# A change to a kernel

A Trainium2 kernel in raw Bass for eight cores. Each change is traced through the code before it is run; then its result is given, and at the end why.

## The inputs

From the reference program:

~~~python
D_MODEL = 1024
BATCH = 8
SEQ = 2048
DEPTH = 2
Q_BLOCK = 128
A_HEADS = 8
A_HEAD_DIM = D_MODEL // 16
A_WIDTH = A_HEADS * A_HEAD_DIM
POOL_WINDOWS = (2, 4, 8, 16)
POOL_GROUPS = len(POOL_WINDOWS)
POOL_WIDTH = D_MODEL // 4
POOL_GROUP_DIM = POOL_WIDTH // POOL_GROUPS
CONV_WIDTH = D_MODEL // 4
CONV_K = 3
N_BRANCH = 3
MIX_WIDTH = A_WIDTH + POOL_WIDTH + CONV_WIDTH
D_FF = 4 * D_MODEL
RMS_EPS = 1e-6
NEG_INF = -1e30
IN_COLS = 3 * A_WIDTH + A_HEADS + POOL_WIDTH + 3 * CONV_WIDTH + N_BRANCH * D_MODEL
def setup_inputs(seed: int = 0) -> dict:
    key = jax.random.key(seed)
    ks = jax.random.split(key, 20)
    def nrm(k, shape, std):
        return jax.random.normal(k, shape, jnp.float32) * std
    d = D_MODEL
    branch_row_scale = jnp.concatenate([
        jnp.full((A_WIDTH,), A_WIDTH ** -0.5, jnp.float32),
        jnp.full((POOL_WIDTH,), POOL_WIDTH ** -0.5, jnp.float32),
        jnp.full((CONV_WIDTH,), CONV_WIDTH ** -0.5, jnp.float32)])
    return {
        'x': nrm(ks[0], (BATCH, SEQ, d), 1.0),
        'c': nrm(ks[1], (BATCH, d), 1.0),
        'w_ada': nrm(ks[2], (DEPTH, d, 6 * d), 0.5 * d ** -0.5),
        'b_ada': nrm(ks[3], (DEPTH, 6 * d), 0.02),
        'g_mix_pre': 1.0 + nrm(ks[4], (DEPTH, d), 0.05),
        'g_mix_post': 1.0 + nrm(ks[5], (DEPTH, d), 0.05),
        'g_ff_pre': 1.0 + nrm(ks[6], (DEPTH, d), 0.05),
        'g_ff_post': 1.0 + nrm(ks[7], (DEPTH, d), 0.05),
        'w_in': nrm(ks[8], (DEPTH, d, IN_COLS), d ** -0.5),
        'b_f': 3.0 + nrm(ks[9], (DEPTH, A_HEADS), 0.1),
        'w_pool': nrm(ks[10], (DEPTH, POOL_GROUPS, POOL_GROUP_DIM, POOL_GROUP_DIM), POOL_GROUP_DIM ** -0.5),
        'pool_scale': 1.0 + nrm(ks[11], (DEPTH, POOL_WIDTH), 0.1),
        'conv_w': nrm(ks[12], (DEPTH, CONV_K, CONV_WIDTH), CONV_K ** -0.5),
        'w_branch': nrm(ks[13], (DEPTH, MIX_WIDTH, d), 1.0) * branch_row_scale[None, :, None],
        'w_out': nrm(ks[14], (DEPTH, d, d), d ** -0.5),
        'w_ff1': nrm(ks[15], (DEPTH, d, D_FF), d ** -0.5),
        'w_ff2': nrm(ks[16], (DEPTH, D_FF, d), D_FF ** -0.5),
    }
~~~

## The kernel

This version passes the check below. Parts that the changes do not touch are left out, as marked.

~~~python
import numpy as np
from contextlib import ExitStack
import concourse.bass as bass
import concourse.mybir as mybir
from concourse.bass_utils import run_bass_kernel_spmd
F32 = mybir.dt.float32
BF16 = mybir.dt.bfloat16
AF = mybir.ActivationFunctionType
ALU = mybir.AluOpType
D = 1024
S = 2048
KD = 8
TT = 512
NT = 4
# ... lines 15 to 27 left out
K1 = 1024
BR_RANGE = ((0, 4), (4, 6), (6, 8))
P2_COLS = (C_CH, C_CC, C_CB, C_PU)
class Sig:
    def __init__(self, sem):
        self.sem = sem
        self.n = 0
        self.at = {}
        self.counting = True
    def mark(self, key, by=1):
        self.n += by
        if self.counting:
            self.at[key] = self.n
        return by
    def __getitem__(self, key):
        return self.at.get(key, 1) if self.counting else self.at[key]
    def start(self):
        self.n = 0
        self.counting = False
class Idle:
    def wait_ge(self, sem, value):
        return self
    def then_inc(self, sem, by):
        return self
# ... lines 52 to 55 left out
class Banks:
# ... lines 57 to 69 left out
    def at(self, key):
        return self.bank.get(key, 0)
    def filled(self, key):
        return self.full[self.bank.get(key, 0)], self.number.get(key, 1)
    def released(self, key):
        return self.free[self.bank.get(key, 0)], self.number.get(key, 1)
    def release(self, key):
        return self.free[self.bank.get(key, 0)]
# ... lines 78 to 81 left out
MODS = [(0, g) for g in range(4, 12)] + [(1, g) for g in range(12)]
# ... lines 83 to 101 left out
    for i, item in enumerate(items):
# ... lines 103 to 106 left out
def fill_plan(l):
    quota, ends = [], []
    for part, gs in enumerate(((0,), (1,), (2, 3))):
# ... lines 110 to 112 left out
        done, at, left = 0, 0, list(items)
# ... lines 114 to 176 left out
def build_nc():
    nc = bass.Bass("TRN2", target_bir_lowering=False, dynamic_dma_scratch_size=8192)
    xT_d = nc.dram_tensor("xT", [NT, 128, KD, TT], F32, kind="ExternalInput").ap()
# ... lines 180 to 191 left out
    xff_d = nc.dram_tensor("xff", [NT, 128, KD, TT], F32, kind="Internal").ap()
    with ExitStack() as st:
        def sb(name, shape, dt):
            return st.enter_context(nc.sbuf_tensor(name, shape, dt))
        def sem(name):
            return st.enter_context(nc.semaphore(name))
        H = sb("H", [128, NT, KD, TT], BF16)
        Y = sb("Y", [128, 16 * K1], BF16)
        X = sb("X", [128, 16 * K1], BF16)
        M = sb("M", [128, 32 * K1], BF16)
# ... lines 202 to 221 left out
        xr = sb("xr", [128, 2, TT], F32)
        ry = sb("ry", [128, 2, TT], F32)
        rx = sb("rx", [128, 2, TT], F32)
        sqy = sb("sqy", [128, 3, TT], BF16)
        sqx = sb("sqx", [128, KD, TT], BF16)
        ps = [st.enter_context(nc.psum_tensor("ps%d" % i, [128, TT], F32)) for i in range(8)]
        def view(region, lo, nbytes, dt):
            piece = region[:, lo // 2:(lo + nbytes) // 2]
            return piece.bitcast(F32) if dt is F32 else piece
        ysl = view(Y, 0, 32 * K1, F32).rearrange("p (i k t) -> p i k t", i=2, k=KD)
        chs = view(Y, 0, 4 * K1, F32).rearrange("p (i t) -> p i t", i=2)
        cbs = view(Y, 4 * K1, 4 * K1, F32).rearrange("p (i t) -> p i t", i=2)
        us = view(Y, 8 * K1, 2 * 2056, F32).rearrange("p (i t) -> p i t", i=2)
        w2s = view(Y, 8 * K1 + 4112, 2112, F32)
        pbf0 = view(Y, 8 * K1 + 4112 + 2112, 1024, BF16)
        gsl = view(Y, 0, 8 * K1, F32).rearrange("p (i t) -> p i t", i=4)
        accs = view(Y, 8 * K1, 4 * K1, F32).rearrange("p (i t) -> p i t", i=2)
        prods = view(Y, 12 * K1, 4 * K1, F32).rearrange("p (i t) -> p i t", i=2)
        brBC = view(Y, 16 * K1, 16 * K1, BF16).rearrange("p (t c n) -> p t c n", t=NT, c=4)
        xsl = view(X, 0, 32 * K1, F32).rearrange("p (i k t) -> p i k t", i=2, k=KD)
        pus = view(X, 0, 2 * 2112, F32).rearrange("p (i t) -> p i t", i=2)
        w1s = view(X, 4224, 2112, F32)
        pbf1 = view(X, 6336, 1024, BF16)
        pbf = (pbf0, pbf1)
# ... lines 246 to 252 stand in the diff
        relus = (bias_sb[:].rearrange("p g h j -> p (g h j)"),
                 sqy[:, 0:2, :].rearrange("p n t -> p (n t)").bitcast(F32))
        def aT(kc, tl):
            at = (16 + 2 * kc, 2 * (kc - 16), 2 * kc)[0 if kc < 16 else 1 if kc < 24 else 2]
            return view(M, (at + tl) * K1, K1, BF16)
        def x_of(l, what, t):
            if what == "mix" and t >= 2:
                return mx2 if t == 2 else mx3
            if what == "p1" and l == 0 and t >= 2:
                return ysl[:, t - 2, :, :]
# ... lines 263 to 271 stand in the diff
            return ring[:, s, :].rearrange("p (k n) -> p k n", k=32)
        banks = Banks([sem("bank%d_full" % i) for i in range(8)], [sem("bank%d_free" % i) for i in range(8)])
        x_in = [Sig(sem("x%d_in" % t)) for t in range(NT)]
        x_start = [[Sig(sem("x%d_start%d" % (t, h))) for h in range(2)] for t in range(NT)]
        x_out = [Sig(sem("x%d_out" % t)) for t in range(NT)]
        cons_in = Sig(sem("cons_in"))
        c_in = Sig(sem("c_in"))
        vec_in = [Sig(sem("vec%d_in" % l)) for l in range(DEPTH)]
        ident_in = Sig(sem("ident_in"))
        mneg_in = Sig(sem("mneg_in"))
        wpool_in = [Sig(sem("wpool%d_in" % i)) for i in range(8)]
# ... lines 283 to 295 stand in the diff
        mod_ready = Sig(sem("mod_ready"))
        xr_ready = Sig(sem("xr_ready"))
        yr_ready = Sig(sem("yr_ready"))
        x_ready = Sig(sem("x_ready"))
# ... lines 300 to 318 stand in the diff
        def y_of(what, t):
            return ysl[:, t % 2, :, :]
        def tables(l):
            if l < 0:
# ... lines 323 to 326 left out
            return tuple({key: at for key, at in table.items()
                          if key[0] != "p1" and key not in (("ff", 2), ("ff", 3), ("f4", 2), ("f4", 3))}
                         for table in every)
        def tensor_program(e):
            turn = [0]
            def open_bank(key, b):
# ... lines 333 to 335 left out
                return ps[b], banks.full[b]
# ... lines 337 to 344 left out
                    e.wait_ge(ring_in[n % RING].sem, ring_in[n % RING][n])
                return n % RING
            def modulation(l, g):
                if l == 0 and g < 4:
# ... lines 349 to 355 stand in the diff
                    for k in range(KD):
                        mm = e.matmul(out[:, jj:jj + 1], lhsT=w[:, k, jj * 128:(jj + 1) * 128],
                                      rhs=sc_bf[:, k:k + 1], start=k == 0, stop=k == KD - 1)
                        if (jj, k) == (3, KD - 1):
                            mm.then_inc(full, 1)
                        if k % 2 == 1:
                            yield
            def x_stats(nl, what, t):
                out, full = open_bank(("st", nl, what, t), 6 if what == "p1" else 7)
                for k in range(KD):
                    e.wait_ge(sqx_ready.sem, sqx_ready[nl, what, t, k])
                    mm = e.matmul(out[:], lhsT=ones_bf[:], rhs=sqx[:, k, :], start=k == 0, stop=k == KD - 1)
                mm.then_inc(full, 1)
            def y_stats(l, what, t, k):
                b = 6 + (t % 2 if what == "f4" else 0)
                if k == 0:
                    open_bank(("st", l, what, t), b)
                e.wait_ge(sqy_ready.sem, sqy_ready[l, what, t, k])
                n = sqy_ready.at.get((l, what, t, k), 1) - 1
                mm = e.matmul(ps[b][:], lhsT=ones_bf[:], rhs=sqy[:, n % 3, :], start=k == 0, stop=k == KD - 1)
                if k < KD - 1:
                    mm.then_inc(sqy_read.sem, sqy_read.mark((l, what, t, k)))
                else:
                    mm.then_inc(banks.full[b], 1)
            def v_unit(l, t, i, pick, fbank):
                if i == 0:
                    if t == 0:
                        e.wait_ge(wf_in.sem, wf_in[l])
                    e.wait_ge(h_ready.sem, h_ready[l, "p1", t, KD - 1])
# ... lines 385 to 387 left out
                for k in range(KD):
# ... lines 389 to 392 left out
                    mf = e.matmul(ps[fbank][:, i * 8:(i + 1) * 8], lhsT=lhs, rhs=wf_bf[:, k, :],
# ... lines 394 to 406 left out
            def qk_unit(l, what, t, c, pick):
                s = ring_slot((what, l))
                out, full = pick((what, l, t, c))
                for k in range(KD):
                    mm = e.matmul(out[:], lhsT=k8(s)[:, k, c * 128:(c + 1) * 128], rhs=H[:, t, k, :],
                                  start=k == 0, stop=k == KD - 1)
                    if k == KD - 1:
                        mm.then_inc(full, 1)
                    yield
            def p2_unit(l, c, t, n, pick):
                s = ring_slot(("p2", l, c))
                out, full = pick(("p2", l, c, t, n))
                for k in range(KD):
                    mm = e.matmul(out[:], lhsT=k8(s)[:, k, n * 128:(n + 1) * 128], rhs=H[:, t, k, :],
                                  start=k == 0, stop=k == KD - 1)
                    if k == KD - 1:
                        mm.then_inc(full, 1)
                    yield
            def pool_unit(l, c, t):
# ... lines 426 to 429 left out
                e.wait_ge(mean_ready.sem, mean_ready[l, c, t])
                e.matmul(out[:], lhsT=wpool_bf[:, l * 2 + c, :], rhs=pbf[t % 2], start=True, stop=True).then_inc(full, 1)
                yield
            def filling(l):
# ... lines 434 to 436 left out
                for part in range(3):
                    for item in fill_items(l, part):
                        what, t = item[0], item[1]
                        if what == "v":
                            yield from v_unit(l, t, item[2], pick, 7)
                        elif what == "cum":
                            yield from cum_unit(l, t, 7)
                        elif what in ("k", "q"):
                            yield from qk_unit(l, what, t, item[2], pick)
                        elif what == "p2":
                            yield from p2_unit(l, t, item[2], item[3], pick)
                        elif what == "pool":
                            yield from pool_unit(l, t, item[2])
                        else:
                            yield from modulation(*MODS[t])
            def logits(l, n):
                g, h, j = STEPS[n]
                out, full = open_bank(("s", l, n), n % 3)
                if h == 0 and j == 0:
                    for c in (2, 3):
                        e.wait_ge(*banks.released(("q", l, g, c)))
# ... lines 458 to 468 stand in the diff
            def mix_values(l, n):
                g, h, j = STEPS[n]
                off = max(0, j * 128 - g * TT)
                b = 3 + h % 2
                if j == 0:
                    open_bank(("o", l, g, h), b)
                    if n == 0:
                        e.wait_ge(vones_ready.sem, vones_ready[l])
                e.wait_ge(*banks.released(("s", l, n)))
                mm = e.matmul(ps[b][:, off:TT], lhsT=V_sb[:, j, h // 2, h % 2 * 64:h % 2 * 64 + 128],
                              rhs=PT[:, n % 8, off:TT], start=j == 0, stop=j == 4 * g + 3)
                if j == 4 * g + 3:
                    mm.then_inc(banks.full[b], 1)
# ... lines 482 to 494 left out
            def gates(l, c):
                s = ring_slot(("p4", l, c))
                for t in range(NT):
                    for b in range(3):
                        out, full = next_bank(("g", l, c, t, b), 8)
                        for k in range(KD):
                            mm = e.matmul(out[:], lhsT=k8(s)[:, k, b * 128:(b + 1) * 128], rhs=H[:, t, k, :],
                                          start=k == 0, stop=k == KD - 1)
                        mm.then_inc(full, 1)
# ... lines 504 to 509 left out
                        if c == 0 and b == 1:
                            e.wait_ge(*banks.released(("pool", l, 1, t)))
                            e.wait_ge(conv_ready.sem, conv_ready[l, 1, t, "conv"])
                        k0, k1 = BR_RANGE[b]
                        for k in range(k0, k1):
                            src = qT[:, t, k, :] if k < 4 else brBC[:, t, k - 4, :]
                            mm = e.matmul(out[:], lhsT=k8(s)[:, k, 384:512], rhs=src, start=k == k0, stop=k == k1 - 1)
                        mm.then_inc(full, 1)
            def out_unit(l, t, c):
                s = ring_slot(("p5", l, c // 4))
                out, full = next_bank(("y", l, t, c), 6)
                if c == 0:
                    e.wait_ge(merged_ready.sem, merged_ready[l, KD - 1, t])
                for k in range(KD):
                    mm = e.matmul(out[:], lhsT=k8(s)[:, k, c % 4 * 128:(c % 4 + 1) * 128], rhs=merged[:, t, k, :],
                                  start=k == 0, stop=k == KD - 1)
                mm.then_inc(full, 1)
            def ff1_unit(l, hf, i):
# ... lines 528 to 532 left out
                for k in range(KD):
                    mm = e.matmul(out[:], lhsT=k8(s)[:, k, cc * 128:(cc + 1) * 128], rhs=H[:, hf * 2 + tl, k, :],
                                  start=k == 0, stop=k == KD - 1)
                mm.then_inc(full, 1)
            def ff2_unit(l, hf, i):
# ... lines 538 to 542 left out
                for kc in range(32):
                    mm = e.matmul(out[:], lhsT=k32(s)[:, kc, :], rhs=aT(kc, tl), start=kc == 0, stop=kc == 31)
# ... lines 545 to 590 left out
        def scalar_program(e):
            last_x_stats = [None]
            squared_y = []
            def square_x(nl, what, t, k):
                src = x_of(nl, "mix" if what == "f1" else "p1", t)
# ... lines 596 to 600 left out
                    e.wait_ge(x_ready.sem, x_ready[nl, "mix", t, k])
                elif nl > 0:
                    e.wait_ge(x_ready.sem, x_ready[nl - 1, "ff", t, k])
# ... lines 604 to 620 left out
            def reciprocal_root(nl, what, t):
                y_side = what in ("mix", "f4")
                dst = (ry if y_side else rx)[:, t % 2, :]
                key = ("st", nl, what, t)
                e.wait_ge(*banks.filled(key))
                if y_side:
                    if what == "mix" and t >= 2:
                        e.wait_ge(x_ready.sem, x_ready[nl, "mix", t - 2, KD - 1])
                    elif what == "f4" and t < 2:
                        e.wait_ge(x_ready.sem, x_ready[nl, "mix", t + 2, KD - 1])
                    elif what == "f4":
                        e.wait_ge(x_ready.sem, x_ready[nl, "ff", t - 2, KD - 1])
                    elif nl > 0:
                        e.wait_ge(x_ready.sem, x_ready[nl - 1, "ff", t + 2, KD - 1])
                else:
                    if t >= 2:
                        e.wait_ge(xr_ready.sem, xr_ready[nl, what, t - 2, KD - 1])
                    elif what == "f1":
                        e.wait_ge(xr_ready.sem, xr_ready[nl, "p1", t + 2, KD - 1])
                    elif nl > 0:
                        e.wait_ge(xr_ready.sem, xr_ready[nl - 1, "f1", t + 2, KD - 1])
                if (nl, what, t) == (0, "p1", 0):
                    e.wait_ge(const_ready.sem, const_ready["eps"])
                e.activation(out=dst, in_=ps[banks.at(key)][:], func=AF.Ln, bias=eps_t[:], scale=1.0 / D).then_inc(
                    banks.release(key), 1)
                e.wait_ge(*banks.released(key))
                e.activation(out=dst, in_=dst, func=AF.Exp, scale=-0.5).then_inc(
                    rstd_ready.sem, rstd_ready.mark((nl, what, t)))
            def modulate(nl, what, t, k):
                sh0, col0 = (0, 0) if what == "p1" else (24, 16)
                if k == 0:
                    if what == "f1":
                        e.wait_ge(*banks.filled(("g", nl, KD - 1, NT - 1, 2)))
                    elif nl > 0:
                        e.wait_ge(*banks.filled(("f1", nl - 1, t // 2, 63)))
                e.wait_ge(xr_ready.sem, xr_ready[nl, what, t, k])
                e.activation(out=H[:, t, k, :], in_=xr[:, k % 2, :], func=AF.Identity,
                             bias=mod_sb[:, nl, sh0 + k:sh0 + k + 1],
                             scale=der[:, nl, col0 + k:col0 + k + 1]).then_inc(
                    h_ready.sem, h_ready.mark((nl, what, t, k)))
            def evict(key, out):
                e.wait_ge(*banks.filled(key))
                e.activation(out=out, in_=ps[banks.at(key)][:], func=AF.Copy).then_inc(banks.release(key), 1)
            def evict_v(l, t, i):
                key = ("v", l, t, i)
                e.wait_ge(*banks.filled(key))
                pv = ps[banks.at(key)][:].rearrange("p (a b c) -> p a b c", b=2, c=64)
                vs = V_sb[:, 4 * t + i, :, :].rearrange("p a (b c) -> p a b c", b=3)[:, :, 0:3:2, :]
                e.activation(out=vs, in_=pv, func=AF.Copy).then_inc(banks.release(key), 1)
# ... lines 670 to 672 left out
                    softplus_ready.sem, softplus_ready.mark((l, t, 0)))
                e.wait_ge(softplus_ready.sem, softplus_ready[l, t, 0])
                e.activation(out=sp_t[:], in_=sp_t[:], func=AF.Ln, bias=1.0).then_inc(
                    softplus_ready.sem, softplus_ready.mark((l, t, 1)))
            def qkv_unit(l, t, i):
# ... lines 678 to 691 stand in the diff
                e.activation(out=PT[:, n % 8, off:TT], in_=ps[n % 3][:, off:TT], func=AF.Exp,
                             bias=bias_sb[:, g, h, j:j + 1], scale=0.125).then_inc(banks.release(("s", l, n)), 1)
            def take_sums(l, g, h):
                pr = slice(h % 2 * 64, h % 2 * 64 + 64)
                lr = slice((1 - h % 2) * 64, (1 - h % 2) * 64 + 64)
# ... lines 697 to 700 left out
                elif g > 0:
                    e.wait_ge(att_ready.sem, att_ready[l, g - 1, h // 2 + 2])
                e.wait_ge(*banks.filled(key))
                e.activation(out=xr[pr, slot, :], in_=ps[banks.at(key)][lr, :], func=AF.Copy).then_inc(
                    sums_ready.sem, sums_ready.mark((l, g, h)))
                if g == 0:
                    e.activation(out=rx[pr, slot, :], in_=ps[banks.at(key)][pr, :], func=AF.Copy).then_inc(
                        banks.release(key), 1)
            def conv_pool(l, c, t, n):
# ... lines 710 to 712 left out
                if s == 0 and n == 0:
                    if l == 0:
                        e.wait_ge(xr_ready.sem, xr_ready[0, "p1", 3, KD - 1])
                    else:
                        e.wait_ge(x_ready.sem, x_ready[l - 1, "ff", 3, KD - 1])
                        e.wait_ge(x_out[2].sem, x_out[2][l - 1, "ff"])
                        e.wait_ge(xr_ready.sem, xr_ready[l, "p1", 3, KD - 1])
                if s >= 2:
                    p, q = divmod(s - 2, 4)
                    e.wait_ge(conv_ready.sem, conv_ready[l, p, q, "conv"])
                    if n == 3:
                        e.wait_ge(mean_ready.sem, mean_ready[l, p, q])
                        e.wait_ge(win_ready.sem, win_ready[l, (s - 1) // 4, (s - 1) % 4])
                dst = {0: chs[:, s % 2, :], 2: cbs[:, s % 2, :], 3: pus[:, s % 2, 16:528]}[n]
                evict(("p2", l, c, t, n), dst)
            def pooled(l, c, t):
                key = ("pool", l, c, t)
                e.wait_ge(*banks.filled(key))
                e.activation(out=brBC[:, t, c, :], in_=ps[banks.at(key)][:], func=AF.Identity,
                             scale=vec_sb[:, l, V_PSCALE + c:V_PSCALE + c + 1]).then_inc(banks.release(key), 1)
# ... lines 733 to 764 left out
                        e.wait_ge(x_ready.sem, x_ready[l, "mix", t - 2, c])
# ... lines 766 to 821 left out
        def vector_program(e):
            def modulation(l, g):
# ... lines 824 to 827 left out
                e.wait_ge(*banks.filled(key))
# ... lines 829 to 846 left out
            def multiply(nl, what, t, k):
                src = x_of(nl, "mix" if what == "f1" else "p1", t)
                if k == 0:
                    e.wait_ge(rstd_ready.sem, rstd_ready[nl, what, t])
                    if (nl, what, t) == (0, "p1", 0):
                        e.wait_ge(mod_ready.sem, mod_ready[0, 3])
                        e.wait_ge(*banks.released(("mod", 0, 1)))
                if products[k % 2]:
                    e.wait_ge(h_ready.sem, h_ready[products[k % 2]])
                products[k % 2] = (nl, what, t, k)
                e.tensor_tensor(out=xr[:, k % 2, :], in0=src[:, k, :], in1=rx[:, t % 2, :],
                                op=ALU.mult).then_inc(xr_ready.sem, xr_ready.mark((nl, what, t, k)))
            def residual(l, what, t, k):
                gcol0 = 8 if what == "mix" else 24
                yk, xk = y_of(what, t)[:, k, :], x_of(l, what, t)[:, k, :]
                if k == 0:
                    e.wait_ge(rstd_ready.sem, rstd_ready[l, "mix" if what == "mix" else "f4", t])
                    if what == "mix":
# ... lines 865 to 867 left out
                    if what == "mix" or t >= 2:
# ... lines 869 to 875 left out
            def evict(key, out):
                e.wait_ge(*banks.filled(key))
                e.tensor_copy(out=out, in_=ps[banks.at(key)][:]).then_inc(banks.release(key), 1)
            def evict_v(l, t, i):
                key = ("v", l, t, i)
                e.wait_ge(*banks.filled(key))
# ... lines 882 to 887 stand in the diff
                if t > 0:
                    e.wait_ge(*banks.filled(("cum", l, t - 1)))
                elif l > 0:
                    e.wait_ge(*banks.filled(("cum", l - 1, 3)))
                e.tensor_tensor(out=sp_t[:], in0=ps[banks.at(key)][:, 0:32], in1=vec_sb[:, l, V_BF:V_BF + 32],
                                op=ALU.add).then_inc(banks.release(key), 1)
            def attention_bias(l, t):
                key = ("cum", l, t)
                p = ps[banks.at(key)]
                if t == 0:
                    e.memset(pre[:, 0, :], 0.0).then_inc(bias_ready.sem, bias_ready.mark((l, "prefix", 0)))
                e.wait_ge(*banks.filled(key))
# ... lines 900 to 904 left out
                e.tensor_tensor(out=Gh[:, :, 4 * t:4 * t + 4].rearrange("p h j -> p j h"),
                                in0=p[:, 0:32].rearrange("p (j h) -> p j h", h=8),
                                in1=pre[:, 4 * t:4 * t + 4, :], op=ALU.add).then_inc(banks.release(key), 1)
# ... lines 908 to 915 left out
                e.tensor_tensor(out=bias_sb[:, t, :, 0:n], in0=Gh[:, :, 0:n],
                                in1=ctr[:, t, :].unsqueeze(2).broadcast_to([128, 8, n]), op=ALU.subtract).then_inc(
                    bias_ready.sem, bias_ready.mark((l, t)))
            def qkv_unit(l, t, i):
# ... lines 920 to 928 stand in the diff
                    attention_bias(l, t)
            def divide_pair(l, g, h):
                slot = h // 2 % 2
                key = ("o", l, g, h)
                if g == 1:
                    pr = slice(h % 2 * 64, h % 2 * 64 + 64)
                    e.wait_ge(sums_ready.sem, sums_ready[l, g, h])
                    e.tensor_copy(out=rx[pr, slot, :], in_=ps[banks.at(key)][pr, :]).then_inc(banks.release(key), 1)
# ... lines 937 to 940 left out
                e.reciprocal(out=xr[:, slot, :], in_=xr[:, slot, :]).then_inc(div_ready.sem, div_ready.mark((l, g, h)))
                e.wait_ge(div_ready.sem, div_ready[l, g, h])
                e.tensor_tensor(out=qT[:, g, h // 2, :], in0=rx[:, slot, :], in1=xr[:, slot, :], op=ALU.mult).then_inc(
                    att_ready.sem, att_ready.mark((l, g, h // 2)))
            def divide(l, g, h):
                pr = slice(h % 2 * 64, h % 2 * 64 + 64)
                lr = slice((1 - h % 2) * 64, (1 - h % 2) * 64 + 64)
                key = ("o", l, g, h)
                b = banks.at(key)
                e.wait_ge(*banks.filled(key))
                e.reciprocal(out=xr[lr, h % 2, :], in_=ps[b][lr, :]).then_inc(
                    div_ready.sem, div_ready.mark((l, g, h)))
                e.wait_ge(div_ready.sem, div_ready[l, g, h])
                e.tensor_tensor(out=qT[pr, g, h // 2, :], in0=ps[b][pr, :], in1=xr[lr, h % 2, :],
                                op=ALU.mult).then_inc(banks.release(key), 1)
            def convolve(l, c, t):
# ... lines 957 to 961 left out
                if t == 0:
                    e.memset(u[:, 0:2], 0.0).then_inc(conv_ready.sem, conv_ready.mark((l, c, t, "halo")))
                else:
                    e.tensor_copy(out=u[:, 0:2], in_=us[:, 1 - s % 2, 512:514]).then_inc(
                        conv_ready.sem, conv_ready.mark((l, c, t, "halo")))
                e.wait_ge(*banks.released(("p2", l, c, t, 0)))
                e.wait_ge(*banks.filled(key))
                e.tensor_tensor(out=u[:, 2:514], in0=ps[banks.at(key)][:], in1=ch, op=ALU.mult).then_inc(
                    banks.release(key), 1)
                e.wait_ge(conv_ready.sem, conv_ready[l, c, t, "halo"])
                e.wait_ge(*banks.released(key))
                e.tensor_scalar(out=ch, in0=u[:, 2:514], scalar1=cw(2), scalar2=None, op0=ALU.mult).then_inc(
                    conv_ready.sem, conv_ready.mark((l, c, t, "tap2")))
                e.wait_ge(conv_ready.sem, conv_ready[l, c, t, "tap2"])
                e.scalar_tensor_tensor(out=ch, in0=u[:, 0:512], scalar=cw(0), in1=ch, op0=ALU.mult,
                                       op1=ALU.add).then_inc(conv_ready.sem, conv_ready.mark((l, c, t, "tap0")))
                e.wait_ge(conv_ready.sem, conv_ready[l, c, t, "tap0"])
                e.scalar_tensor_tensor(out=ch, in0=u[:, 1:513], scalar=cw(1), in1=ch, op0=ALU.mult,
                                       op1=ALU.add).then_inc(conv_ready.sem, conv_ready.mark((l, c, t, "tap1")))
            def gate_conv(l, c, t):
                s = 4 * c + t
                e.wait_ge(conv_ready.sem, conv_ready[l, c, t, "tap1"])
                e.wait_ge(*banks.released(("p2", l, c, t, 2)))
                e.tensor_tensor(out=brBC[:, t, 2 + c, :], in0=chs[:, s % 2, :], in1=cbs[:, s % 2, :],
                                op=ALU.mult).then_inc(conv_ready.sem, conv_ready.mark((l, c, t, "conv")))
            def window_means(l, c, t):
# ... lines 988 to 991 left out
                lo, hi = slice(0, 64), slice(64, 128)
                if s >= 2:
                    p, q = divmod(s - 2, 4)
                    e.wait_ge(*banks.filled(("pool", l, p, q)))
# ... lines 996 to 998 left out
                for prs, sums in ((lo, w1s), (hi, w2s)):
                    e.scalar_tensor_tensor(out=pb[prs, :], in0=sums[prs, 16:528], scalar=invw[prs, :], in1=pu[prs, :],
                                           op0=ALU.mult, op1=ALU.subtract).then_inc(
                        mean_ready.sem, mean_ready.mark((l, c, t)))
                    if t == 0:
                        e.tensor_tensor(out=head16[prs, :], in0=sums[prs, 16:32], in1=invc[prs, :],
                                        op=ALU.mult).then_inc(
                            mean_ready.sem, mean_ready.mark((l, c, "head")))
                        e.wait_ge(mean_ready.sem, mean_ready.n)
                        e.tensor_tensor(out=pb[prs, 0:16], in0=head16[prs, :], in1=pu[prs, 0:16],
                                        op=ALU.subtract).then_inc(
                            mean_ready.sem, mean_ready.mark((l, c, t)))
            def attention(l):
                _, ends = PLAN[l]
                heads = {n + (3 if i < 16 else 1): i for i, n in HEAD_END.items()}
                for n in range(len(STEPS) + 4):
                    for item in ends[n] if n < len(STEPS) else ():
                        what = item[0]
                        if what == "v":
                            evict_v(l, item[1], item[2])
                            if item[2] == 3:
# ... lines 1020 to 1027 stand in the diff
                            if i == 1:
                                convolve(l, c, t)
                                if s > 0:
                                    window_means(l, (s - 1) // 4, (s - 1) % 4)
                            elif i == 2:
                                gate_conv(l, c, t)
                            elif i == 3 and s == 7:
                                window_means(l, c, t)
                        elif what == "mod":
                            modulation(*MODS[item[1]])
# ... lines 1038 to 1043 left out
            def gates(l, c):
                for t in range(NT):
                    acc = accs[:, t % 2, :]
                    for b in range(3):
# ... lines 1048 to 1051 left out
                        e.wait_ge(*banks.filled(key))
                        e.tensor_tensor(out=out, in0=ps[banks.at(key)][:], in1=gsl[:, i % 4, :], op=ALU.mult).then_inc(
                            banks.release(key), 1)
# ... lines 1055 to 1057 left out
                        if b == 1:
                            e.wait_ge(*banks.released(("b", l, c, t, 0)))
                            e.tensor_tensor(out=acc, in0=acc, in1=out, op=ALU.add).then_inc(
                                term_ready.sem, term_ready.mark((l, c, t)))
                        else:
                            e.wait_ge(term_ready.sem, term_ready[l, c, t])
                            e.tensor_tensor(out=merged[:, t, c, :], in0=acc, in1=out, op=ALU.add).then_inc(
                                merged_ready.sem, merged_ready.mark((l, c, t)))
            def out_unit(l, t, c):
                if c % 2 == 0:
                    if t >= 2:
                        e.wait_ge(x_ready.sem, x_ready[l, "mix", t - 2, c])
                    evict(("y", l, t, c), y_of("mix", t)[:, c, :])
            def ff1_unit(l, hf, i):
# ... lines 1072 to 1074 left out
                if hf == 0 and (kc, tl) in ((16, 0), (24, 0)):
                    t = 2 if kc == 16 else 3
                    e.wait_ge(x_out[t].sem, x_out[t][l, "mix"])
                e.wait_ge(*banks.released(key))
                e.tensor_tensor(out=aT(kc, tl), in0=relus[i % 2], in1=relus[i % 2], op=ALU.mult).then_inc(
                    a_ready.sem, a_ready.mark((l, hf, i)))
# ... lines 1081 to 1112 left out
        def gpsimd_program(e):
            loaded = [0]
            def last_group(key):
                what, l = key[0], key[1]
                return {"v": lambda: ("f", l, 3), "k": lambda: ("k", l, 3, 3), "q": lambda: ("q", l, 3, 3),
                        "p2": lambda: ("p2", l, key[2], 3, 3), "p4": lambda: ("b", l, key[2], 3, 2),
                        "p5": lambda: ("y", l, 3, key[2] * 4 + 3), "f2": lambda: ("f1", l, key[2], key[3] * 8 + 7),
                        "f3": lambda: ("y2", l, key[2], key[3], 1)}[what]()
# ... lines 1121 to 1144 left out
            def next_weights():
# ... lines 1146 to 1148 left out
                if n >= RING:
                    e.wait_ge(*banks.filled(last_group(RING_ORDER[n - RING])))
                if key[0] == "v":
                    l = key[1]
                    if l > 0:
                        e.wait_ge(*banks.filled(("f", l - 1, 3)))
                    e.dma_start(out=wf_bf[:], in_=w_in_d[l].rearrange("(k p) n -> p k n", p=128)[:, :, C_F:C_F + 8]
                                ).then_inc(wf_in.sem, wf_in.mark(l, 16))
                for dst, src in pieces(key, s):
                    e.dma_start(out=dst, in_=src).then_inc(ring_in[s].sem, ring_in[s].mark(n, 16))
            def ada(l, g):
# ... lines 1160 to 1169 stand in the diff
                hi = slice(64, 128)
                e.wait_ge(*banks.released(("p2", l, c, t, 3)))
                if s > 0:
                    e.wait_ge(mean_ready.sem, mean_ready[l, (s - 1) // 4, (s - 1) % 4])
                if t == 0:
# ... lines 1175 to 1190 left out
                    win_ready.sem, win_ready.mark((l, c, t, 8)))
                e.wait_ge(win_ready.sem, win_ready[l, c, t, 8])
                e.tensor_tensor(out=w2s[hi, 15:528], in0=w1s[hi, 15:528], in1=w1s[hi, 7:520], op=ALU.add).then_inc(
                    win_ready.sem, win_ready.mark((l, c, t)))
            def value_ones(l):
# ... lines 1196 to 1201 stand in the diff
                    for item in ends[n]:
                        what = item[0]
                        if what in ("v", "k", "q") and item[1:] == (3, 3):
                            next_weights()
                        elif what == "p2" and item[3] == 3:
# ... lines 1207 to 1214 stand in the diff
            for _ in range(3):
                next_weights()
            e.memset(wpool_bf[:], 0.0).then_inc(wzero_ready.sem, wzero_ready.mark(0))
            value_ones(0)
            e.dma_start(out=ident_bf[:], in_=cons_d[:, CON_ID:CON_ID + 128]).then_inc(
                ident_in.sem, ident_in.mark(0, 16))
            e.dma_start(out=mneg_bf[:], in_=cons_d[:, CON_MNEG:CON_MNEG + 128]).then_inc(
                mneg_in.sem, mneg_in.mark(0, 16))
            e.wait_ge(wzero_ready.sem, wzero_ready[0])
            for l in range(DEPTH):
                for g in range(4):
# ... lines 1226 to 1233 stand in the diff
                end = RING_NO[("q", l + 1)] + 1 if l < DEPTH - 1 else len(RING_ORDER)
                while loaded[0] < end:
# ... lines 1236 to 1241 stand in the diff
            def store(t, dst, src, key):
                e.dma_start(out=dst, in_=src).then_inc(x_out[t].sem, x_out[t].mark(key, 16))
            e.dma_start(out=c_sb[:], in_=cT_d).then_inc(c_in.sem, c_in.mark(0, 16))
            e.dma_start(out=vec_sb[:, 0, :], in_=vecs_d[0]).then_inc(vec_in[0].sem, vec_in[0].mark(0, 16))
            def first_x(t):
                for half in range(2):
                    k0 = half * 4
                    e.dma_start(out=x_of(0, "p1", t)[:, k0:k0 + 4, :], in_=xT_d[t, :, k0:k0 + 4, :]).then_inc(
# ... lines 1250 to 1257 left out
            for l in range(DEPTH):
                src = xT_d if l == 0 else xff_d
                last = l == DEPTH - 1
                if l == 0:
                    e.wait_ge(*banks.filled(("mod",) + MODS[-1]))
                else:
# ... lines 1264 to 1274 stand in the diff
                for t in (2, 3):
                    e.wait_ge(x_ready.sem, x_ready[l, "mix", t, KD - 1])
                    store(t, xmix_d[l, t - 2], x_of(l, "mix", t), (l, "mix"))
                for t in range(NT):
                    e.wait_ge(x_ready.sem, x_ready[l, "ff", t, KD - 1])
                    if last:
                        store(t, ov[:, :, tsl(t)], xsl[:, t % 2, :, :], (l, "ff"))
                    else:
                        store(t, xff_d[t], xsl[:, t % 2, :, :], (l, "ff"))
                    if t < 2:
                        e.wait_ge(x_out[t].sem, x_out[t][l, "ff"])
                        e.wait_ge(x_out[t + 2].sem, x_out[t + 2][l, "mix"])
                        if not last:
                            e.wait_ge(xr_ready.sem, xr_ready[l + 1, "p1", t, KD - 1])
                        load(t + 2, xsl[:, t, :, :], xmix_d[l, t], (l, "ff"))
            for t in range(NT):
                e.wait_ge(x_out[t].sem, x_out[t][DEPTH - 1, "ff"])
# ... lines 1292 to 1296 left out
        block = st.enter_context(nc.Block())
# ... lines 1298 to 1303 left out
def _consts():
# ... lines 1305 to 1310 left out
    for c in range(2):
        for half in range(2):
            w = wins[c * 2 + half]
            rows = slice(half * 64, half * 64 + 64)
# ... lines 1315 to 1355 left out
~~~

## The check

Each version is built for the chip and then run in the instruction-level simulator with its race detector on. The run must end, and the outputs must be finite and agree with the reference within bounds. A version can fail by a data race, a semaphore race, a deadlock, NaN or inf, wrong values, a read of memory that it has not written, or a refusal by the build. The simulator fills memory that was never written with NaN and refuses most reads of bytes that still belong to an earlier tile.

## Change 1, to the kernel above

~~~diff
--- before.py
+++ after.py
@@ -246,7 +246,11 @@
         qT = view(M, 0, 16 * K1, BF16).rearrange("p (t c n) -> p t c n", t=NT, c=4)
         kT = view(M, 16 * K1, 16 * K1, BF16).rearrange("p (t c n) -> p t c n", t=NT, c=4)
         V_sb = view(M, 32 * K1, 24 * K1, BF16).rearrange("p (a b c) -> p a b c", a=16, b=4)
-        PT = view(M, 56 * K1, 8 * K1, BF16).rearrange("p (n t) -> p n t", n=8)
+        qo_m = view(M, 56 * K1, 8 * K1, BF16).rearrange("p (t c n) -> p t c n", t=2, c=4)
+        qo_x = view(X, 16 * K1, 8 * K1, BF16).rearrange("p (t c n) -> p t c n", t=2, c=4)
+        PT = view(X, 24 * K1, 8 * K1, BF16).rearrange("p (n t) -> p n t", n=8)
+        def q_odd(t):
+            return qo_m[:, t, :, :] if t < 2 else qo_x[:, t - 2, :, :]
         merged = view(M, 16 * K1, 32 * K1, BF16).rearrange("p (t k n) -> p t k n", t=NT, k=KD)
         mx2 = view(M, 0, 16 * K1, F32).rearrange("p (k t) -> p k t", k=KD)
         mx3 = view(M, 48 * K1, 16 * K1, F32).rearrange("p (k t) -> p k t", k=KD)
@@ -263,9 +267,10 @@
             return xsl[:, t % 2, :, :]
         def mod_slot(l, g):
             if l == 0 and g < 4:
-                return view(M, g * 8 * K1, 8 * K1, BF16).rearrange("p (k n) -> p k n", k=KD)
-            i = MODS.index((l, g)) % 3
-            return view(X, (8 + 8 * i) * K1, 8 * K1, BF16).rearrange("p (k n) -> p k n", k=KD)
+                return view(M, (16 + g * 8) * K1, 8 * K1, BF16).rearrange("p (k n) -> p k n", k=KD)
+            if MODS.index((l, g)) % 2 == 1:
+                return sqx[:]
+            return view(X, 8 * K1, 8 * K1, BF16).rearrange("p (k n) -> p k n", k=KD)
         def k8(s):
             return ring[:, s, :].rearrange("p (k n) -> p k n", k=KD)
         def k32(s):
@@ -283,13 +288,14 @@
         wf_in = Sig(sem("wf_in"))
         ring_in = [Sig(sem("ring%d_in" % i)) for i in range(RING)]
         first_mod_in = [Sig(sem("first_mod%d_in" % g)) for g in range(4)]
-        mod_in = [Sig(sem("mod%d_in" % i)) for i in range(3)]
+        mod_in = [Sig(sem("mod%d_in" % i)) for i in range(2)]
         sc_ready = Sig(sem("sc_ready"))
         sqy_ready = Sig(sem("sqy_ready"))
         sqx_ready = Sig(sem("sqx_ready"))
         rstd_ready = Sig(sem("rstd_ready"))
         h_ready = Sig(sem("h_ready"))
         softplus_ready = Sig(sem("softplus_ready"))
+        half_ready = Sig(sem("half_ready"))
         sums_ready = Sig(sem("sums_ready"))
         relu_ready = Sig(sem("relu_ready"))
         const_ready = Sig(sem("const_ready"))
@@ -300,19 +306,21 @@
         bias_ready = Sig(sem("bias_ready"))
         div_ready = Sig(sem("div_ready"))
         att_ready = Sig(sem("att_ready"))
+        qhalf_ready = Sig(sem("qhalf_ready"))
         conv_ready = Sig(sem("conv_ready"))
         mean_ready = Sig(sem("mean_ready"))
         term_ready = Sig(sem("term_ready"))
         merged_ready = Sig(sem("merged_ready"))
         a_ready = Sig(sem("a_ready"))
         vones_ready = Sig(sem("vones_ready"))
+        qzero_ready = Sig(sem("qzero_ready"))
         wzero_ready = Sig(sem("wzero_ready"))
         win_ready = Sig(sem("win_ready"))
         sqy_read = Sig(sem("sqy_read"))
         sigs = x_in + [s for pair in x_start for s in pair] + x_out + vec_in + wpool_in + ring_in + first_mod_in + mod_in + [
             cons_in, c_in, ident_in, mneg_in, wf_in, sc_ready, sqy_ready, sqx_ready, rstd_ready, h_ready,
             softplus_ready, sums_ready, att_ready, relu_ready, const_ready, mod_ready, xr_ready, yr_ready, x_ready, bias_ready,
-            div_ready, conv_ready, mean_ready, term_ready, merged_ready, a_ready, vones_ready, wzero_ready,
+            div_ready, conv_ready, mean_ready, term_ready, merged_ready, a_ready, vones_ready, qzero_ready, qhalf_ready, half_ready, wzero_ready,
             win_ready, sqy_read]
         def on_act(t, i):
             return t < 2 and i % 2 == 1
@@ -349,7 +357,7 @@
                     e.wait_ge(first_mod_in[g].sem, first_mod_in[g][0])
                 else:
                     i = MODS.index((l, g))
-                    e.wait_ge(mod_in[i % 3].sem, mod_in[i % 3][i])
+                    e.wait_ge(mod_in[i % 2].sem, mod_in[i % 2][i])
                 w = mod_slot(l, g)
                 out, full = open_bank(("mod", l, g), 7)
                 for jj in range(4):
@@ -458,11 +466,13 @@
                 if (l, n) == (0, 0):
                     e.wait_ge(ident_in.sem, ident_in[0])
                     e.wait_ge(mneg_in.sem, mneg_in[0])
-                pr = slice(h % 2 * 64, h % 2 * 64 + 64)
+                if n == 0:
+                    e.wait_ge(qzero_ready.sem, qzero_ready[l])
+                q = qT[:, g, :, :] if h % 2 == 0 else q_odd(g)
                 off = max(0, j * 128 - g * TT)
                 diag = j >= 4 * g
-                mm = e.matmul(out[:, off:TT], lhsT=kT[pr, j // 4, h // 2, j % 4 * 128:(j % 4 + 1) * 128],
-                              rhs=qT[pr, g, h // 2, off:TT], start=True, stop=not diag)
+                mm = e.matmul(out[:, off:TT], lhsT=kT[:, j // 4, h // 2, j % 4 * 128:(j % 4 + 1) * 128],
+                              rhs=q[:, h // 2, off:TT], start=True, stop=not diag)
                 if diag:
                     mm = e.matmul(out[:, off:off + 128], lhsT=ident_bf[:], rhs=mneg_bf[:], start=False, stop=True)
                 mm.then_inc(full, 1)
@@ -678,14 +688,25 @@
                 if on_act(t, i):
                     if i < 4:
                         evict_v(l, t, i)
+                    elif i < 8:
+                        evict(("k", l, t, i - 4), kT[:, t, i - 4, :])
                     else:
-                        what, dst = ("k", kT) if i < 8 else ("q", qT)
-                        evict((what, l, t, i % 4), dst[:, t, i % 4, :])
+                        key = ("q", l, t, i - 8)
+                        e.wait_ge(*banks.filled(key))
+                        e.activation(out=qT[0:64, t, i - 8, :], in_=ps[banks.at(key)][0:64, :], func=AF.Copy).then_inc(
+                            half_ready.sem, half_ready.mark(key))
+                        e.activation(out=q_odd(t)[64:128, i - 8, :], in_=ps[banks.at(key)][64:128, :],
+                                     func=AF.Copy).then_inc(banks.release(key), 1)
                 if i == 4:
                     softplus(l, t)
             def probabilities(l, n):
                 g, h, j = STEPS[n]
                 off = max(0, j * 128 - g * TT)
+                if n == 0:
+                    if l == 0:
+                        e.wait_ge(xr_ready.sem, xr_ready[0, "p1", 1, KD - 1])
+                    else:
+                        e.wait_ge(x_out[3].sem, x_out[3][l - 1, "ff"])
                 if h == 0 and j == 0:
                     e.wait_ge(bias_ready.sem, bias_ready[l, g])
                 e.wait_ge(*banks.filled(("s", l, n)))
@@ -882,6 +903,18 @@
                 pv = ps[banks.at(key)][:].rearrange("p (a b c) -> p a b c", b=2, c=64)
                 vs = V_sb[:, 4 * t + i, :, :].rearrange("p a (b c) -> p a b c", b=3)[:, :, 0:3:2, :]
                 e.tensor_copy(out=vs, in_=pv).then_inc(banks.release(key), 1)
+            def evict_q(l, t, c):
+                key = ("q", l, t, c)
+                if (t, c) == (2, 0):
+                    if l == 0:
+                        e.wait_ge(h_ready.sem, h_ready[0, "p1", 1, KD - 1])
+                    else:
+                        e.wait_ge(x_out[3].sem, x_out[3][l - 1, "ff"])
+                        e.wait_ge(h_ready.sem, h_ready[l, "p1", 3, KD - 1])
+                e.wait_ge(*banks.filled(key))
+                e.tensor_copy(out=qT[0:64, t, c, :], in_=ps[banks.at(key)][0:64, :]).then_inc(
+                    qhalf_ready.sem, qhalf_ready.mark(key))
+                e.tensor_copy(out=q_odd(t)[64:128, c, :], in_=ps[banks.at(key)][64:128, :]).then_inc(banks.release(key), 1)
             def forget_gates(l, t):
                 key = ("f", l, t)
                 e.wait_ge(*banks.filled(key))
@@ -920,9 +953,10 @@
                 if not on_act(t, i):
                     if i < 4:
                         evict_v(l, t, i)
+                    elif i < 8:
+                        evict(("k", l, t, i - 4), kT[:, t, i - 4, :])
                     else:
-                        what, dst = ("k", kT) if i < 8 else ("q", qT)
-                        evict((what, l, t, i % 4), dst[:, t, i % 4, :])
+                        evict_q(l, t, i - 8)
                 if i == 3:
                     forget_gates(l, t)
                 if i == 8:
@@ -1020,8 +1054,10 @@
                                 forget_gates(l, item[1])
                         elif what == "cum":
                             attention_bias(l, item[1])
-                        elif what in ("k", "q"):
-                            evict((what, l, item[1], item[2]), (kT if what == "k" else qT)[:, item[1], item[2], :])
+                        elif what == "k":
+                            evict(("k", l, item[1], item[2]), kT[:, item[1], item[2], :])
+                        elif what == "q":
+                            evict_q(l, item[1], item[2])
                         elif what == "p2":
                             c, t, i = item[1:]
                             s = 4 * c + t
@@ -1160,10 +1196,10 @@
                 return w_ada_d[l].rearrange("(k p) n -> p k n", p=128)[:, :, g * 512:(g + 1) * 512]
             def mod_weights(i):
                 l, g = MODS[i]
-                if i >= 3:
-                    e.wait_ge(*banks.filled(("mod",) + MODS[i - 3]))
+                if i >= 2:
+                    e.wait_ge(*banks.filled(("mod",) + MODS[i - 2]))
                 e.dma_start(out=mod_slot(l, g), in_=ada(l, g)).then_inc(
-                    mod_in[i % 3].sem, mod_in[i % 3].mark(i, 16))
+                    mod_in[i % 2].sem, mod_in[i % 2].mark(i, 16))
             def windows(l, c, t):
                 s = 4 * c + t
                 pu = pus[:, s % 2, :]
@@ -1196,6 +1232,22 @@
                 if l > 0:
                     e.wait_ge(*banks.filled(("y2", l - 1, 1, KD - 1, 1)))
                 e.memset(V_sb[:, :, :, 64:128], 1.0).then_inc(vones_ready.sem, vones_ready.mark(l))
+            def query_zeros(l):
+                if l > 0:
+                    e.wait_ge(*banks.filled(("y2", l - 1, 1, KD - 1, 1)))
+                else:
+                    e.wait_ge(*banks.filled(("mod", 0, 1)))
+                e.memset(qT[64:128, :, :, :].rearrange("p t c n -> p (t c n)"), 0.0).then_inc(
+                    qzero_ready.sem, qzero_ready.mark((l, 0)))
+                e.memset(qo_m[0:64, :, :, :].rearrange("p t c n -> p (t c n)"), 0.0).then_inc(
+                    qzero_ready.sem, qzero_ready.mark((l, 1)))
+                if l > 0:
+                    e.wait_ge(x_out[3].sem, x_out[3][l - 1, "ff"])
+                    e.wait_ge(xr_ready.sem, xr_ready[l, "p1", 3, KD - 1])
+                else:
+                    e.wait_ge(xr_ready.sem, xr_ready[0, "p1", 1, KD - 1])
+                e.memset(qo_x[0:64, :, :, :].rearrange("p t c n -> p (t c n)"), 0.0).then_inc(
+                    qzero_ready.sem, qzero_ready.mark(l))
             def attention(l):
                 _, ends = PLAN[l]
                 for n in range(len(STEPS)):
@@ -1207,8 +1259,8 @@
                             if item[2] == 3:
                                 next_weights()
                             windows(l, item[1], item[2])
-                        elif what == "mod" and item[1] + 3 < len(MODS):
-                            mod_weights(item[1] + 3)
+                        elif what == "mod" and item[1] + 2 < len(MODS):
+                            mod_weights(item[1] + 2)
             for g in (2, 3, 0, 1):
                 e.dma_start(out=mod_slot(0, g), in_=ada(0, g)).then_inc(
                     first_mod_in[g].sem, first_mod_in[g].mark(0, 16))
@@ -1226,8 +1278,9 @@
                     r0 = (g % 2) * 64
                     e.dma_start(out=wpool_bf[r0:r0 + 64, l * 2 + g // 2, r0:r0 + 64], in_=w_pool_d[l, g]).then_inc(
                         wpool_in[l * 4 + g].sem, wpool_in[l * 4 + g].mark(0, 16))
-            e.wait_ge(xr_ready.sem, xr_ready[0, "p1", 1, KD - 1])
-            for i in range(3):
+            query_zeros(0)
+            e.wait_ge(*banks.filled(("st", 0, "p1", 3)))
+            for i in range(2):
                 mod_weights(i)
             for l in range(DEPTH):
                 attention(l)
@@ -1236,6 +1289,7 @@
                     next_weights()
                 if l < DEPTH - 1:
                     value_ones(l + 1)
+                    query_zeros(l + 1)
         def sync_program(e):
             def load(t, dst, src, key):
                 e.dma_start(out=dst, in_=src).then_inc(x_in[t].sem, x_in[t].mark(key, 16))
@@ -1264,11 +1318,11 @@
                     for t in range(NT):
                         e.wait_ge(x_out[t].sem, x_out[t][l - 1, "ff"])
                     e.wait_ge(xr_ready.sem, xr_ready[l, "p1", 3, KD - 1])
-                load(1, xsl[:, 1, :, :], src[1], (l, "mix"))
                 e.wait_ge(mean_ready.sem, mean_ready[l, 1, 3])
                 e.wait_ge(*banks.filled(("pool", l, 1, 3)))
                 load(0, xsl[:, 0, :, :], src[0], (l, "mix"))
                 e.wait_ge(*banks.filled(("o", l, 3, 7)))
+                load(1, xsl[:, 1, :, :], src[1], (l, "mix"))
                 load(3, mx3, src[3], (l, "mix"))
                 e.wait_ge(*banks.filled(("b", l, KD - 1, NT - 1, 0)))
                 load(2, mx2, src[2], (l, "mix"))
~~~

### Trace

1. Hunks in order.
   - Views: `PT` moves from M 56K to X 24K..32K. New `qo_m` is M 56K..64K, `qo_x` is X 16K..24K, and `q_odd(t)` picks between them.
   - `mod_slot`: the first four groups move from `g * 8 * K1` to `(16 + g * 8) * K1` in M. Later groups alternate between X 8K..16K and `sqx`.
   - Semaphores: `mod_in` shrinks from 3 to 2; `half_ready`, `qhalf_ready`, `qzero_ready` are added and listed in `sigs`. The PE modulation wait uses `% 2`.
   - `logits`: full 128-row `kT` against `qT` or `q_odd`, with a `qzero_ready` wait at n == 0.
   - Scalar: q is evicted in two halves; `probabilities` gets a wait at n == 0.
   - Vector: `evict_q` in halves, used by `qkv_unit` and `attention`.
   - GpSimd: `mod_weights` depth 2, new `query_zeros`, a new wait on the p1 statistics of tile 3.
   - Sync: `load(1, xsl[:, 1...])` moves behind `filled(("o", l, 3, 7))`.

2. View bounds. `view` takes bytes. M is 32·1024 bf16 = 64 KiB, X is 32 KiB. `qT` is M 0..16K, `kT` 16K..32K, `V_sb` 32K..56K (16·4·192·2 = 24 KiB), `qo_m` 56K..64K. In X: `pus`, `w1s` and `pbf1` end at 7360, the mod slot is 8K..16K, `qo_x` 16K..24K, `PT` 24K..32K. No new pair overlaps among the attention tiles. `sqx` is 8·512·2 = 8 KiB, exactly one mod slot.

3. First modulation weights. With the new formula g = 0 is M 16K..24K, g = 1 is 24K..32K, g = 2 is 32K..40K, g = 3 is 40K..48K. So g = 2 and g = 3 now lie in `V_sb` (bytes 32K..48K of M). Before, the four covered 0..32K and left `V_sb` alone. Question: who else touches `V_sb` early?

4. The GpSimd start-up runs `for g in (2, 3, 0, 1): e.dma_start(out=mod_slot(0, g), ...).then_inc(first_mod_in[g].sem, ...)`. Next come three `next_weights()`, the `wpool_bf` memset, and `value_ones(0)`. For l = 0, `value_ones` skips its only wait (`if l > 0:`) and issues `e.memset(V_sb[:, :, :, 64:128], 1.0)`. The numbering leaves no hidden line between `def value_ones(l):` and that memset.

   For n = 0, 1, 2, `next_weights` skips `if n >= RING` unless RING is below 3; even that wait would concern weight banks. The printed v branch has no wait at l = 0. Lines 1146 to 1148 are left out and are not guessed at. Nothing printed waits on `first_mod_in` on this queue.

5. Overlap in bytes. `V_sb` row (a, b) starts at 32K + (4a + b)·384 bytes; columns 64..127 are bytes 128..255 of it. Row 0 gives M 32K+128..32K+256, inside `mod_slot(0, 2)`. A middle row, (a, b) = (5, 1), starts at 32K + 8064 and is written from 32K + 8192 on, inside `mod_slot(0, 3)`. The last row (15, 3) lies beyond 48K. All 128 partitions are written by both sides. About a third of groups 2 and 3 is hit.

6. Does issue order protect it? The DMA and the memset are issued from the same engine, but the Trainium skill's DMA page gives only the completion semaphore as the point where data has landed; issue from a queue orders nothing further. The memset runs on the Q7 cores while 16 DMA engines write the same bytes. The DMAs increment `first_mod_in[2]` and `[3]`, and only PE waits on those, `e.wait_ge(first_mod_in[g].sem, first_mod_in[g][0])`. For the DMA into `mod_slot(0, 3)` this is an unordered write-write pair.

   The same memset is unordered with PE too: modulation reads `w[:, k, jj * 128:...]` from those bytes after `first_mod_in`, while `vones_ready` is waited for only in `mix_values`. Either order loses: ones in the weights, or weights in the ones columns used for softmax sums.

7. Zeroing `qT`. `query_zeros(0)` waits on `filled(("mod", 0, 1))`, the last group of the first set in load order. The new slots no longer touch `qT`, so the rows 64..127 of M 0..16K have no earlier printed owner. `qo_m` rows 0..63 likewise. For `qo_x` it waits `xr_ready[0, "p1", 1, KD - 1]`: `x_of(0, "p1", 1)` is `xsl[:, 1]`, and that multiply follows the squares through `rstd_ready`. Closed by that wait.

8. Odd q halves. Scalar or vector copies rows 64..127 into `q_odd(t)` and zeros fill rows 0..63; `qT` is the mirror. Each half is written before `logits`, given `qzero_ready[l]`, the third count, and `released(("q", ...))`. The first half-copy signals another semaphore, but the ScalarE and VectorE queues are strict FIFO and the second copy's increment follows it on the same engine. Lines 455 to 457 show the release wait for c = 2, 3 only with h == 0; earlier c are ordered by the same eviction sequence where one engine makes them, while the scalar share for t < 2 rests on `on_act` (odd i), so c = 3 covers it.

9. `sqx` as a mod slot. The first load follows `filled(("st", 0, "p1", 3))`, whose increment is on the last PE matmul reading `sqx`. PE completes matmuls in program order, so earlier reads are done. Reuse at f1 follows `x_ready[nl, "mix", ...]`, behind sync's wait on `("mod",) + MODS[-1]`. Closed.

10. Ring of two. Index i waits for `MODS[i - 2]` filled, same slot and same semaphore parity; loads 0 and 1 at the start, then `item[1] + 2` up to 19. Trips i = 2, 10, 19 reuse slots 0, 0, 1. Consistent.

11. `PT` in X. The tile-1 load now follows `filled(("o", l, 3, 7))`, after the last PE read of `PT`. For l = 1, `x_out[3]` guards the tile-3 store from `xsl[:, 1]`. The vector order around `evict_q(1, 2, 0)` and the tile-3 multiply is in lines left out, so a cycle there stays undecided.

12. Ranking. The undecided order in step 11 arises only in layer 1. Steps 4 to 6 are met in the first instructions and hold on every schedule: the DMA into `mod_slot(0, 2)` and `mod_slot(0, 3)` against the `V_sb` memset, with no wait. Wrong values would also follow, but the race detector should meet the overlap first. The forecast is a data race.

Verdict before the run: it fails with a data race (chance of passing: 3 in 100).

### Result

The version failed with a data race.

~~~text
RaceCondition: Single-core race (core 0)
WRITE(M) without proper synchronization with prior op READ(M) which is PE instruction #1, but this WRITE is only synchronized with PE instructions through #0.
Prior Instruction I-48 :  PE Matmult out=[dt.float32@ps7_set:[[512, 128], [1, 1]]] in=[dt.bfloat16@sc_bf_set:[[8, 128], [1, 1]], dt.bfloat16@M_set+16384:[[32768, 128], [1, 128]]] start_tensor_calc=True stop_tensor_calc=False tile_size=(128, 128) tile_position=(0, 0) 
Current Instruction I-21178 :  PL Memset out=[dt.bfloat16@M_set+16448:[[32768, 128], [192, 64], [1, 64]]] mode=Const constant=16256  update:S[vones_ready]++1
~~~

## Trying a fix

Steps 4 to 6 found it: `M_set+16384` elements is byte 32K, `mod_slot(0, 2)`, read by PE #1; the Pool memset at `M_set+16448` is `V_sb` row 0's ones in `value_ones(0)`. That memset needs `filled(("mod", 0, 1))`, which also orders it after the weight DMAs.

~~~diff
--- before.py
+++ after.py
@@ -1232,4 +1232,6 @@
                 if l > 0:
                     e.wait_ge(*banks.filled(("y2", l - 1, 1, KD - 1, 1)))
+                else:
+                    e.wait_ge(*banks.filled(("mod", 0, 1)))
                 e.memset(V_sb[:, :, :, 64:128], 1.0).then_inc(vones_ready.sem, vones_ready.mark(l))
             def query_zeros(l):
~~~

PE reaches that count after reading all four first groups, each behind its own DMA wait, so both overlaps close. The weight loads it needs are issued earlier, and the delayed ident, mask and pool weights serve only attention, so no cycle is visible. The main risk is a fault hidden so far: the layer 1 order around `evict_q(1, 2, 0)` rests on left-out lines. Chance of passing: 77 in 100.

The patched version failed with a data race.

~~~text
RaceCondition: Serialization hazard (Pool instruction with Q7 core 4 writing SBUF partitions 64-79 then Pool instruction with Q7 core 0 writing SBUF partitions 64-79): the earlier instruction is Pool instruction #14 and engine Pool is only synchronized with Pool instructions through #13 when the current instruction issues; two Q7 cores both reading, or both writing, the same 16 SBUF partitions at the same time can corrupt data and hang the Pool engine (seen on trn2 hardware). Make the Pool engine wait for the earlier instruction's completion before it issues the current one.
Earlier instruction:
I-21179 :  PL Memset out=[dt.bfloat16@M_set+16448:[[32768, 128], [192, 64], [1, 64]]] mode=Const constant=16256  update:S[vones_ready]++1
Current instruction:
I-21192 :  PL Memset out=[dt.bfloat16@M_set+2097152:[[32768, 64], [1, 8192]]] mode=Const constant=0  update:S[qzero_ready]++1
~~~

### A second try, on top of the first

The first race is gone; the next Pool pair now shows. I-21179 is the `V_sb` memset over 128 partitions, in which Q7 core 4 writes partitions 64-79. I-21192 is `e.memset(qT[64:128, ...])`: cores are counted from its start partition, so core 0 writes 64-79. Both may run together, since nothing makes Pool wait for instruction #14. The change's `query_zeros` set this off. It must wait for `vones_ready[l]` before the `qT` memset. The next window instruction over 128 partitions also puts core 4 on partitions that core 0 zeroes here; as a precaution `query_zeros` also ends with a wait for `qzero_ready[l]`. The `qo_m` and `qo_x` memsets start at partition 0 and keep cores 0 to 3 on partitions 0 to 63, as the full memset does, and need nothing between them.

~~~diff
--- before.py
+++ after.py
@@ -1240,4 +1240,5 @@
                 else:
                     e.wait_ge(*banks.filled(("mod", 0, 1)))
+                e.wait_ge(vones_ready.sem, vones_ready[l])
                 e.memset(qT[64:128, :, :, :].rearrange("p t c n -> p (t c n)"), 0.0).then_inc(
                     qzero_ready.sem, qzero_ready.mark((l, 0)))
@@ -1251,4 +1252,5 @@
                 e.memset(qo_x[0:64, :, :, :].rearrange("p t c n -> p (t c n)"), 0.0).then_inc(
                     qzero_ready.sem, qzero_ready.mark(l))
+                e.wait_ge(qzero_ready.sem, qzero_ready[l])
             def attention(l):
                 _, ends = PLAN[l]
~~~

Both waits count memsets already issued on Pool, so they cannot form a cycle, and any later increment follows them. They separate the two core mappings before and after the half-partition memset, in both layers. What remains is the layer 1 order of `evict_q` and tile 3, and the reuse of X and `sqx`, which no run has reached yet; these look covered by the printed waits. Chance of passing: 77 in 100.

The patched version passed the check.

The last run confirms both orderings in the simulator; the patched version was not run on a chip. The patch cures both faults and keeps the change. It gives up Pool running ahead: the ones and later start-up DMAs wait for PE, and the final `qzero_ready` wait holds the queue. No run tested that wait alone, and its reason, a "window instruction over 128 partitions", rests partly on left-out lines. The second try's words that the layer 1 order of `evict_q` and tile 3 looks "covered by the printed waits" go too far: as the first try says, that order rests on left-out lines. The printed code shows no other place to mend.

## Why change 1 failed

Two rules decide the case. By the first message, a write must be ordered after an earlier read of the same bytes. Before the change, the first four weight groups lay in M 0..32K, disjoint from `V_sb`, so `value_ones(0)` needed no wait there. The `("mod", 0, 1)` wait that the change put in `query_zeros` comes later on the Pool queue than the ones memset and cannot protect it.

By the second message, two Q7 cores may not both write the same 16 partitions at once, so Pool must wait for the earlier instruction. Before the change no half-partition memset of `qT` followed the ones memset.

A chip could be harmed by the first fault too (not run): engines synchronize only through semaphores by the Trainium skill's architecture page, so ones can replace weights, or the weight DMA can replace the ones. For the second, the message itself names corruption and a hang of the Pool engine, seen on trn2 hardware.

The trace in hindsight. The forecast of a data race was right, and steps 3 to 6 decided it: the overlap, the start-up order and the missing wait hold.

Step 12 misses the reported pair: it says that "the DMA into `mod_slot(0, 2)` and `mod_slot(0, 3)` against the `V_sb` memset" is what the detector should meet first. The pair reported is the PE read against that memset, which step 6 had as its second pair. The message says nothing of the DMA pair; the wait in `value_ones` orders that one too. Step 6 goes too far with "Either order loses": if the weights land and PE reads them before the memset, nothing is lost, and that is the order which the patch enforces.

Step 7 looked for owners of the bytes that `query_zeros` clears, but not at which Q7 cores write the partitions, so the trace missed the second fault. Step 11 left the layer 1 order open because of left-out lines. The patched version keeps that order and passes, so the simulator meets no deadlock there.

To carry over. When a change moves a start-up buffer within a shared region, list every tile now covering those bytes and check that each early write to them, such as a memset whose wait applies only for `l > 0`, is ordered after the buffer's last reader, by its own wait or an earlier one.
